# A change to a kernel

A Trainium2 kernel in raw Bass. Each change is traced through the code before it is run; then its result is given, and at the end why.

## The inputs

From the reference program:

~~~python
D_MODEL = 1024
BATCH = 1
SEQ = 1024
DEPTH = 2
DEC_BATCH = 8
DEC_SEQ = 4
PAST_LEN = 512
PAGE_SIZE = 128
HEAD_DIM = 128
N_MIXERS = 2
DIL_GROUPS = ((128, 1), (512, 4), (2048, 16))
N_GROUPS = len(DIL_GROUPS)
HEADS_PER_GROUP = 4
N_HEADS_A = N_GROUPS * HEADS_PER_GROUP
WIDTH_A_QKV = N_HEADS_A * HEAD_DIM
WIDTH_A_OUT = HEADS_PER_GROUP * HEAD_DIM
N_MEM = 256
MEM_HEADS = 4
WIDTH_MEM = MEM_HEADS * HEAD_DIM
N_HEADS_B = 8
WIDTH_B = N_HEADS_B * HEAD_DIM
CONV_W = 4
CHUNK = 64
BRANCH_A = WIDTH_A_OUT + WIDTH_MEM
BRANCH_B = WIDTH_B + WIDTH_MEM
IN_A = 3 * WIDTH_A_QKV + WIDTH_MEM + BRANCH_A
IN_B = 3 * WIDTH_B + 2 * N_HEADS_B + WIDTH_MEM + BRANCH_B
N_LAYERS_A = (DEPTH + 1) // 2
N_LAYERS_B = DEPTH // 2
N_BUCKETS = 32
MAX_EXACT = N_BUCKETS // 2
MAX_DIST = 2048
EPS = 1e-6
NEG = -1e30
SCALE = HEAD_DIM ** -0.5
kernel_name = 'dilated_swa_gated_delta_hybrid_step'
_drawn_inputs = setup_inputs
def setup_inputs(seed: int = 0) -> dict:
    key = jax.random.key(seed)
    ks = iter(jax.random.split(key, 32))
    def nrm(shape, scale):
        return jax.random.normal(next(ks), shape, jnp.float32) * scale
    def win(g):
        return (N_LAYERS_A, DEC_BATCH, min(DIL_GROUPS[g][0], PAST_LEN), HEADS_PER_GROUP, HEAD_DIM)
    mem_shape = (DEPTH, DEC_BATCH, N_MEM, MEM_HEADS, HEAD_DIM)
    dt = jnp.exp(jax.random.uniform(next(ks), (N_LAYERS_B, N_HEADS_B), jnp.float32,
                                    math.log(1e-3), math.log(1e-1)))
    return {
        'x_prompt': nrm((BATCH, SEQ, D_MODEL), 1.0),
        'x_sample': nrm((DEC_BATCH, DEC_SEQ, D_MODEL), 1.0),
        'cache_win_k0': nrm(win(0), 1.0),
        'cache_win_v0': nrm(win(0), 1.0),
        'cache_win_k1': nrm(win(1), 1.0),
        'cache_win_v1': nrm(win(1), 1.0),
        'cache_win_k2': nrm(win(2), 1.0),
        'cache_win_v2': nrm(win(2), 1.0),
        'state_conv': nrm((N_LAYERS_B, DEC_BATCH, CONV_W - 1, 3 * WIDTH_B), 1.0),
        'state_delta': nrm((N_LAYERS_B, DEC_BATCH, N_HEADS_B, HEAD_DIM, HEAD_DIM), 0.1),
        'cache_mem_k': nrm(mem_shape, 1.0),
        'cache_mem_v': nrm(mem_shape, 1.0),
        'mem_prompt': nrm((BATCH, N_MEM, D_MODEL), 1.0),
        'norm_w': 1.0 + nrm((DEPTH, D_MODEL), 0.02),
        'final_norm_w': 1.0 + nrm((D_MODEL,), 0.02),
        'rel_bias': nrm((N_BUCKETS, N_HEADS_A), 0.5),
        'w_in_a': nrm((N_LAYERS_A, D_MODEL, IN_A), D_MODEL ** -0.5),
        'w_out_a': nrm((N_LAYERS_A, BRANCH_A, D_MODEL), BRANCH_A ** -0.5),
        'w_in_b': nrm((N_LAYERS_B, D_MODEL, IN_B), D_MODEL ** -0.5),
        'conv_w': nrm((N_LAYERS_B, CONV_W, 3 * WIDTH_B), CONV_W ** -0.5),
        'a_log': jnp.log(jax.random.uniform(next(ks), (N_LAYERS_B, N_HEADS_B), jnp.float32, 1.0, 16.0)),
        'dt_bias': jnp.log(jnp.expm1(dt)),
        'o_norm_w': 1.0 + nrm((N_LAYERS_B, HEAD_DIM), 0.02),
        'w_out_b': nrm((N_LAYERS_B, BRANCH_B, D_MODEL), BRANCH_B ** -0.5),
        'w_mem_kv': nrm((DEPTH, D_MODEL, 2 * WIDTH_MEM), D_MODEL ** -0.5),
    }
def setup_inputs(seed=0):
    import zlib
    import numpy as np
    out = dict(_drawn_inputs(seed))
    spreads = {}
    factors = {}
    for name, (base, spread) in spreads.items():
        noise = np.random.default_rng([zlib.crc32(name.encode()), seed]).standard_normal(out[name].shape)
        drawn = base * np.exp(spread * noise) if base else spread * noise
        out[name] = jnp.asarray(drawn.astype(out[name].dtype))
    for name, factor in factors.items():
        out[name] = (out[name] * factor).astype(out[name].dtype)
    return out
~~~

## The kernel

This version passes the check below. Parts that the changes do not touch are left out, as marked.

~~~python
import math
from contextlib import ExitStack
import numpy as np
import concourse.bass as bass
from concourse import mybir
from concourse.alu_op_type import AluOpType as ALU
F32 = mybir.dt.float32
ACT = mybir.ActivationFunctionType
AX = mybir.AxisListType.X
P = 128
D = 1024
KD = D // P
SEQ = 1024
NT = SEQ // P
NB, DT = 8, 4
NS = NB * DT
TOK = SEQ + NS
E = 128
H = 4
# ... lines 20 to 23 left out
HB = 8
# ... lines 25 to 28 left out
NBUCKET = 32
EPS = 1e-6
NEG = -1e30
SCALE = E ** -0.5
OW = E + 2
RING = 4
# ... lines 35 to 45 left out
def shape_constants():
    y = np.arange(3 * P)
    toep = []
# ... lines 49 to 52 left out
    toep = np.stack(toep, 1)
# ... lines 54 to 64 left out
    unit = j // DT == i // DT
    mats = [np.eye(P), j <= i, np.ones((P, P)),
# ... lines 67 to 75 left out
    mats = np.stack([np.asarray(m, np.float32) for m in mats], 1)
# ... lines 77 to 80 left out
(M_SCUM, M_SONE, M_SGE, M_SGT, M_SBLK, M_HSEL) = range(M_LEV + LEVELS, M_LEV + LEVELS + 6)
NMATS = M_HSEL + 1
def after(eng, sem, value):
    if not isinstance(value, int) or value > 0:
        eng.wait_ge(sem, value)
class Chain:
    def __init__(self, nc, eng, name):
        self.eng, self.sem, self.n = eng, nc.alloc_semaphore(name), 0
# ... lines 89 to 103 left out
def build(nc, ins, outs):
    (x_prompt, x_sample, ck0, cv0, ck1, cv1, ck2, cv2, state_conv, state_delta, cmk, cmv, mem_prompt,
     norm_w, final_w, rel_bias, w_in_a, w_out_a, w_in_b, conv_w, a_log, dt_bias, o_norm_w, w_out_b,
     w_mem, c_toep, c_samp, c_mats) = ins
    (y_prompt, y_sample, pk0, pv0, pk1, pv1, pk2, pv2, p_conv, p_delta, p_mk, p_mv,
     sk0, sv0, sk1, sv1, sk2, sv2, s_conv, s_delta) = outs
    dram = lambda name, shape: nc.dram_tensor(name, shape, F32, kind="Internal").ap()
    x1 = dram("x1", [TOK, D])
    toep = dram("toep", [3 * H, P, 3 * P])
    sampb = dram("sampb", [H, 6, DT, P])
# ... lines 114 to 127 left out
    mats = take(NMATS, P)
    mat = lambda m: mats[:, m, :]
    ident = mat(M_ID)
    hT = take(KD, TOK)
    brT = take(12, TOK)
# ... lines 133 to 138 left out
    bias_s = take(6, P)
    stat = take(64)
    epsc = take(1)
    rbase = at[0]
    bank = [nc.alloc_psum_tensor(f"bank{i}", [P, 512], F32) for i in range(8)]
    copies = nc.alloc_semaphore("copies")
    stored = {n: nc.alloc_semaphore(f"stored_{n}") for n in (
        "mem", "kv", "new_rows", "state", "conv", "sample_states0", "sample_states1", "y0", "y1")}
    phase_sems = []
    def sem(name):
        phase_sems.append(nc.alloc_semaphore(name))
        return phase_sems[-1]
    def phase_over():
        nc.clear_and_free_semaphores(list(phase_sems))
        phase_sems.clear()
        nc.all_engine_barrier()
    halves = lambda b, w: b[:, :].rearrange("p (s c) -> p s c", c=w)
    b01 = None
    at[0] = rbase
    qkv = take(2, 3, TOK)
    vtok, ktok = take(NT, P), take(NT, P)
    sS, pr, pT = take(2, 256), take(2, 256), take(2, 256)
    b01 = take(2 * H, 256)
    b2 = take(H, P)
    mvh = take(2, P)
    ocomb = take(NT, P)
    wcomb = take(4, 3 * NT)
# ... lines 166 to 245 stand in the diff
        nn = [sum(t[1] for t in tiles[:n + 1]) for n in range(N)]
        src = lambda n: xn[:, n % 2] if tiles[n][1] else xs[:, n % 3]
# ... lines 248 to 257 stand in the diff
                    act.wait_ge(tr, 2 * n + 1)
# ... lines 259 to 264 stand in the diff
                        nc.scalar.activation(junk[0:rows], xs[0:rows, n % 3], ACT.Square,
                                             accum_out=stat[0:rows, n:n + 1]).then_inc(sq, 1)
                        act.wait_ge(sq, nn[n])
                        nc.scalar.activation(stat[0:rows, 16 + n:17 + n], stat[0:rows, n:n + 1], ACT.Sqrt,
                                             scale=1.0 / D, bias=epsc[0:rows]).then_inc(root, 1)
                    if n:
                        evacuate(n - 1)
                evacuate(N - 1)
# ... lines 273 to 284 stand in the diff
                        own(nc.vector.reciprocal(stat[0:rows, 32 + n:33 + n], stat[0:rows, 16 + n:17 + n]))
                        after(dve, tr, 2 * (n - 1))
                        nc.vector.scalar_tensor_tensor(out=xn[0:rows, n % 2], in0=xs[0:rows, n % 3],
                                                       scalar=stat[0:rows, 32 + n:33 + n], in1=wb[0:rows],
                                                       op0=ALU.mult, op1=ALU.mult).then_inc(normed, 1)
                    if n:
                        evacuate(n - 1)
# ... lines 292 to 297 stand in the diff
                    else:
# ... lines 299 to 318 left out
    norm_phase("in_", rbase, [(P, 1)] * NT + [(NS, 1), (P, 0), (P, 0)], load_in, norm_w[0], dest_in)
    phase_over()
    at[0] = rbase
# ... lines 322 to 332 stand in the diff
                for dst, src in ((p_mk, mk_tok), (p_mv, mv)):
                    sp.dma_start(dst[l, 0].rearrange("(c p) h e -> p c (h e)", p=P),
                                 src[:, 2 * l:2 * l + 2, :]).then_inc(mem_out, 16)
            sp.wait_ge(mem_out, 64)
        @block.tensor
        def _(pe):
            def turn(b):
                pe.wait_ge(mem_ev, b + 1)
                after(pe, mem_tev, b - 1)
                src = mkT[:, (b // 8) * H + b % 4, :] if b % 8 < 4 else vT_m[:, b % 2]
# ... lines 343 to 348 stand in the diff
                for k in range(KD):
                    i = nc.tensor.matmul(bank[b % 2][:, 0:NMEM], ring.slots[:, b % RING, k, :],
# ... lines 351 to 356 left out
        def _(act):
            for b in range(NMB):
                act.wait_ge(ring.used, b + 1)
                if b % 8 >= 4:
                    after(act, mem_tr, b - 1)
                dst = mkT[:, (b // 8) * H + b % 4, :] if b % 8 < 4 else vT_m[:, b % 2]
# ... lines 363 to 368 stand in the diff
                nc.vector.tensor_copy(dst, bank[2 + b % 2][:, 0:NMEM].rearrange("p (c e) -> p c e", e=E)
                                      ).then_inc(mem_tev, 1)
    phase_over()
    NSTAGE = 4 * H
    B0 = NMB
    w_a = w_in_a[0]
    ENT = (14, 14, 16, 12)
    EBASE = (0, 14, 28, 44, 56)
# ... lines 377 to 388 left out
    wide = lambda g, u: g == 3 or (g == 0 and u > 0) or (g == 1 and u >= 4)
    kprev = lambda g, u: u - 1 if g == 0 else u - 4
    (pj_done, pj_read, sc_done, sc_read, mx_done, p_done, p_norm, t_done, t_read, pv_done, o_read,
     og_out, og_in, comb_w, comb_e, comb_o) = (sem(n) for n in (
# ... lines 393 to 398 left out
    unit = lambda s, u: 8 * s + u
    with nc.Block() as block:
        @block.sync
        def _(sp):
# ... lines 403 to 407 left out
            for s in range(NSTAGE):
                h, g = s // 4, s % 4
                e0 = EBASE[g] + 56 * h
                if g < 3:
                    sp.wait_ge(t_read, e0 + (6, 6, 8)[g])
                    for src, dst in ((ktok, (pk0, pk1, pk2)[g]), (vtok, (pv0, pv1, pv2)[g])):
# ... lines 414 to 418 left out
                        else:
                            for r in range(2):
                                sp.dma_start(d.rearrange("(i a r) e -> r i a e", a=8, r=2)[r],
                                             src[64 * r:64 * r + 64, :, :]).then_inc(kv_out, 16)
# ... lines 423 to 440 left out
        def _(pe):
            def piece(s, j):
                i, part_ = j // 3, j % 3
                b = 3 * s + i
                if part_ == 0:
                    ring.wait(pe, B0 + b)
                after(pe, pj_read, 3 * b + part_ - 2)
                for k in range(KD):
                    rhs = hT[:, k, part_ * 512:(part_ + 1) * 512] if part_ < 2 else hT[:, k, SEQ:TOK]
                    dst = bank[part_][:, 0:rhs.shape[1]]
                    m = nc.tensor.matmul(dst, ring.slots[:, (B0 + b) % RING, k, :], rhs,
                                         start=k == 0, stop=k == KD - 1)
                m.then_inc(pj_done if part_ < 2 else ring.used, 1)
# ... lines 454 to 458 left out
            def scores(s, u):
# ... lines 460 to 464 left out
                elif wide(g, u):
                    c = 0
                    o = (u - 1) * P if g == 0 else u % 4
                    k = qkv[:, s % 2, 1, o:o + 256] if g == 0 else qkv[:, s % 2, 1, o:o + 1021:4]
# ... lines 469 to 477 stand in the diff
                else:
# ... lines 479 to 484 stand in the diff
                    w = pT[:, x % 2, c * P:(c + 1) * P]
                    if g == 3:
                        m = nc.tensor.matmul(oB[:, 0:P], mv[:, c, h * E:(h + 1) * E], w,
                                             start=c == cs[0], stop=c == 1)
# ... lines 489 to 491 left out
                m.then_inc(pv_done, 1)
            for j in range(9):
                piece(0, j)
            for s in range(NSTAGE):
                h, g = s // 4, s % 4
                more = s + 1 < NSTAGE
# ... lines 498 to 500 left out
                if g < 3:
                    e = EBASE[g] + 56 * h
                    for t in range(4):
                        turn(e + t, [(c, permuted(qkv[:, s % 2, 2], g, 2 * t + c)) for c in range(2)])
                    for t, us in enumerate(((6, 7), (4, 5)) if g == 0 else ((4, 5), (6, 7)) if g == 1 else
# ... lines 506 to 516 stand in the diff
                    for t in range(4):
                        turn(EBASE[3] + 56 * h + 8 + t, [(c, ocomb[:, 2 * t + c, :]) for c in range(2)])
        @block.scalar
        def _(act):
            def piece(s, j):
# ... lines 522 to 527 left out
                if part_ < 2:
                    act.wait_ge(pj_done, 2 * b + part_ + 1)
                    src, dst = bank[part_][:, :], qkv[:, s % 2, i, part_ * 512:(part_ + 1) * 512]
                    if g == 2:
                        src = src.rearrange("e (i r) -> e i r", r=16)
                        dst = qkv[:, s % 2, i, 0:SEQ].rearrange("e (r i) -> e i r", r=16)[:, 32 * part_:32 * part_ + 32]
                else:
                    act.wait_ge(ring.used, B0 + b + 1)
                    src = bank[2][:, 0:NS]
# ... lines 537 to 540 left out
                nc.scalar.activation(dst, src, ACT.Silu if g == 3 and i else ACT.Copy).then_inc(pj_read, 1)
            def exps(s, u):
                g, x = s % 4, unit(s, u)
                c = 0 if wide(g, u) else P
                act.wait_ge(mx_done, x + 1)
                if g == 3:
                    nm, l = stat[:, u:u + 1], stat[:, 8 + u:9 + u]
                    after(act, p_norm, 8 * (s // 4) + u - 7)
                else:
                    o = ow if g else og[0]
                    nm, l = o[:, u, E:E + 1], o[:, u, E + 1:E + 2]
                nc.scalar.activation(pr[:, x % 2, c:256], sS[:, x % 2, c:256], ACT.Exp, bias=nm,
                                     accum_out=l).then_inc(p_done, 1)
            for j in range(9):
                piece(0, j)
            for s in range(NSTAGE):
                more = s + 1 < NSTAGE
# ... lines 558 to 574 stand in the diff
            def top(s, u):
                g, x, h = s % 4, unit(s, u), s // 4
                c = 0 if wide(g, u) else P
# ... lines 578 to 581 left out
                else:
                    bias = b2[:, h, :] if g == 2 else b01[:, g * H + h, c:256]
                    i = nc.vector.scalar_tensor_tensor(out=sS[:, x % 2, c:256], in0=sB[x % 2][:, c:256], scalar=SCALE,
                                                       in1=bias, op0=ALU.mult, op1=ALU.add)
                i.then_inc(sc_read, 1)
# ... lines 587 to 602 stand in the diff
                                                qkv[:, s % 2, 2, u * P:(u + 1) * P], ALU.mult)
# ... lines 604 to 626 left out
            for s in range(NSTAGE):
# ... lines 628 to 638 left out
                    after(dve, og_out, 16 * 4 * h)
# ... lines 640 to 648 stand in the diff
                        e = EBASE[3] + 56 * h + 8 + t
                        dve.wait_ge(t_done, e + 1)
                        nc.vector.tensor_tensor(brT[:, h, t * 256:(t + 1) * 256], tB[e % 2][:, 0:256],
                                                qkv[:, s % 2, 1, t * 256:(t + 1) * 256], ALU.mult).then_inc(t_read, 1)
        @block.gpsimd
# ... lines 654 to 659 stand in the diff
                own(nc.gpsimd.tensor_tensor(ocomb[:, :, :], og[0][:, :, 0:E], w(0), ALU.mult))
                own(nc.gpsimd.tensor_tensor(og[1][:, :, 0:E], og[1][:, :, 0:E], w(1), ALU.mult))
                own(nc.gpsimd.tensor_tensor(og[2][:, :, 0:E], og[2][:, :, 0:E], w(2), ALU.mult))
                own(nc.gpsimd.tensor_tensor(ocomb[:, :, :], ocomb[:, :, :], og[1][:, :, 0:E], ALU.add))
                nc.gpsimd.tensor_tensor(ocomb[:, :, :], ocomb[:, :, :], og[2][:, :, 0:E], ALU.add).then_inc(comb_o, 1)
    phase_over()
    def sample_attention(tag, kcache, vcache, nset, q_of, bias, out_of, new, base):
        at[0] = base
        NC = 6
        N = NB * len(kcache)
# ... lines 670 to 678 left out
        ld = [sem(f"{tag}cache_loaded{i}") for i in range(NC)]
        (ktd, kta, ktv, std, stc, srow, smx, sexp, sn, ptd, pta, ptv, nd, nev, vd, od, ob) = (
            sem(f"{tag}{n}") for n in ("keys_turned", "keys_read_act", "keys_read_dve", "scores", "scores_copied",
# ... lines 682 to 684 left out
        outd = stored["new_rows"]
# ... lines 686 to 689 left out
        with nc.Block() as block:
            @block.sync
            def _(sp):
                for j in range(2 * N):
                    b, c = tile_of(j % N)
                    src, _, _ = (kcache if j < N else vcache)[c]
# ... lines 696 to 701 left out
                if new:
                    sp.wait_ge(nev, 2)
                    for src, dsts in ((kn, (sk0, sk1, sk2)), (vn, (sv0, sv1, sv2))):
# ... lines 705 to 715 stand in the diff
                    b, c = tile_of(i)
                    _, g, ts = kcache[c]
                    if i % 2:
                        pe.wait_ge(ktv, i // 2 + 1)
                    else:
                        pe.wait_ge(kta, i // 2 + 1)
                    for h in range(H):
                        cs = cols(h, b, ts)
                        x = nc.tensor.matmul(bank[2][:, g * P + cs.start:g * P + cs.stop],
                                             kT[:, i % 2, h * P:(h + 1) * P], q_of(g)[:, cs], start=True, stop=True)
                    x.then_inc(std, 1)
# ... lines 727 to 760 left out
                for i in range(N):
# ... lines 762 to 765 left out
                    for h in range(H):
                        cs = cols(h, b, ts)
# ... lines 768 to 777 left out
            def _(act):
                for i in range(0, N, 2):
                    act.wait_ge(ktd, i + 1)
                    if i >= 2:
                        act.wait_ge(std, i - 1)
                    nc.scalar.copy(kT[:, 0, :], bank[0][:, :]).then_inc(kta, 1)
                act.wait_ge(smx, 1)
                nc.scalar.activation(S[:, :, :].rearrange("p a b -> p (a b)"), S[:, :, :].rearrange("p a b -> p (a b)"),
                                     ACT.Exp, bias=m[:, 0:1], scale=1.0, accum_out=m[:, 1:2]).then_inc(sexp, 1)
# ... lines 787 to 855 left out
        (w_in, yd, ya, sq, root, nm, tr, eva, evv, xout) = (sem(f"{tag}{n}") for n in (
            "norm_w_in", "y_done", "y_added", "squared", "root", "normed", "turned", "read_act", "read_dve",
            "stream_out"))
# ... lines 859 to 1000 left out
        def _(sp):
            sp.dma_start(wba, w_in_b[0][:, 3 * WB:3 * WB + 2 * HB].rearrange("(k p) c -> p k c", p=P)).then_inc(gin, 16)
            sp.dma_start(ad[:, 0, :], a_log.to_broadcast([P, HB])).then_inc(gin, 16)
            sp.dma_start(ad[:, 1, :], dt_bias.to_broadcast([P, HB])).then_inc(gin, 16)
            sp.dma_start(wrow, conv_w[0].rearrange("w (b p) -> (w b) p", p=P)).then_inc(gin, 16)
            sp.dma_start(crow, state_conv[0].rearrange("b w c -> (b w) c")).then_inc(gin, 16)
            with nc.allow_non_contiguous_dma(reason="128 words, once"):
                sp.dma_start(onw, o_norm_w.rearrange("a e -> e a")).then_inc(gin, 16)
# ... lines 1009 to 1029 left out
        def _(act):
            act.wait_ge(gin, 96)
            nc.scalar.activation(ad[:, 0, :], ad[:, 0, :], ACT.Exp)
            act.wait_ge(gev, 1)
            nc.scalar.activation(gt[2], gt[1], ACT.Exp, scale=-1.0).then_inc(ge, 1)
            act.wait_ge(ge, 1)
            nc.scalar.activation(gt[3], gt[2], ACT.Ln, bias=1.0).then_inc(ge, 1)
            act.wait_ge(gev, 3)
            nc.scalar.activation(beta, lbeta, ACT.Exp)
            nc.scalar.activation(eg, gc, ACT.Exp)
            nc.scalar.activation(egl, gl, ACT.Exp)
            nc.scalar.activation(eglu, eglu, ACT.Exp)
            nc.scalar.activation(ekd, ekd, ACT.Exp).then_inc(ge, 1)
# ... lines 1043 to 1089 left out
    GR = ((0, 4), (4, 8))
# ... lines 1091 to 1134 left out
    with nc.Block() as block:
        @block.sync
        def _(sp):
            def state_away(h):
                readout(sp, h, f"su{NT - 1}")
                sp.dma_start(p_delta[0, 0, h], S[:, 0, :]).then_inc(s_out, 16)
            for b in range(3 * HB):
                h, i = b // 3, b % 3
                c = i * WB + h * P
                ring.load(sp, B1 + b, w_b[:, c:c + P])
                if i == 1 and h >= 2:
                    state_away(h - 2)
            for h in range(HB - 2, HB):
                state_away(h)
            sp.wait_ge(s_out, 16 * HB)
        @block.tensor
        def _(pe):
            def piece(h, j):
                i, part_ = j // 3, j % 3
                b = 3 * h + i
                if part_ == 0:
                    ring.wait(pe, B1 + b)
                after(pe, pr_, NPB * h + j - 2)
                for k in range(KD):
                    rhs = hT[:, k, part_ * 512:(part_ + 1) * 512] if part_ < 2 else hT[:, k, SEQ:TOK]
                    m = nc.tensor.matmul(bank[part_][:, 0:rhs.shape[1]], ring.slots[:, (B1 + b) % RING, k, :], rhs,
                                         start=k == 0, stop=k == KD - 1)
                m.then_inc(pd if part_ < 2 else ring.used, 1)
# ... lines 1163 to 1180 left out
            for h in range(HB):
                q, k_, v = (qkvT[:, h % 2, i, :] for i in range(3))
                more = h + 1 < HB
# ... lines 1184 to 1231 left out
        def _(act):
            def piece(h, j):
# ... lines 1234 to 1257 left out
            for h in range(HB):
                more = h + 1 < HB
# ... lines 1260 to 1295 left out
        def _(dve):
# ... lines 1297 to 1322 left out
            for h in range(HB):
# ... lines 1324 to 1337 left out
                for gr in range(2):
                    cs = slice(*GR[gr])
                    for name, buf, m in (("rl", LT, M_GT), ("ra", AT, M_GE)):
                        b = left(dve, h, f"{name}{gr}")
                        nc.vector.tensor_tensor(buf[:, cs, :], bk(b), wide4(mat(m)), ALU.add).then_inc(rd_dve, 1)
# ... lines 1343 to 1346 left out
                    for t, (name, buf) in enumerate((("kk", LT), ("qk", AT))):
                        dve.wait_ge(exd, 4 * h + 2 * gr + t + 1)
                        b = left(dve, h, f"{name}{gr}")
                        nc.vector.tensor_tensor(buf[:, cs, :], buf[:, cs, :], bk(b), ALU.mult).then_inc(rd_dve, 1)
                for gr in range(2):
                    cs = slice(*GR[gr])
                    readout(dve, h, f"kk{gr}")
                    own(nc.vector.tensor_tensor(MT[:, cs, :], LT[:, cs, :], wide4(mat(M_LEV)), ALU.mult))
                    nc.vector.tensor_tensor(MT[:, cs, :], wide4(ident), MT[:, cs, :], ALU.subtract).then_inc(mt0, 1)
# ... lines 1356 to 1369 left out
                for c in range(NT):
                    b = left(dve, h, f"ks{c}")
                    nc.vector.scalar_tensor_tensor(out=r_sb[:, c % 2, :], in0=b[:, 0:P], scalar=w[:, NC_, c:c + 1],
                                                   in1=vb[:, c, :], op0=ALU.mult, op1=ALU.add).then_inc(rd_dve, 1)
                    b = left(dve, h, f"av{c}")
                    readout(dve, h, f"qs{c}")
                    nc.vector.tensor_tensor(o_sb[:, c, :], b[:, 0:P], t1[:, c % 2, :], ALU.add).then_inc(rd_dve, 1)
                    b = left(dve, h, f"su{c}")
                    nc.vector.scalar_tensor_tensor(out=S[:, (c + 1) % 2, :], in0=S[:, c % 2, :], scalar=egl[:, col(c, h)],
                                                   in1=b[:, 0:P], op0=ALU.mult, op1=ALU.add).then_inc(rd_dve, 1)
# ... lines 1380 to 1385 left out
        @block.gpsimd
# ... lines 1387 to 1392 stand in the diff
                if h == 0:
# ... lines 1394 to 1416 left out
                nc.gpsimd.tensor_tensor(o_sb[:, :, :], o_sb[:, :, :],
                                        hd[:, h % 2, SO, :].unsqueeze(2).to_broadcast([P, NT, P]), ALU.mult).then_inc(onm, 1)
# ... lines 1419 to 1427 left out
    (p2, pr2d, sc2, scr2, mx2, ex2, nm2, tn2, tr2, pv2, or2, zo2, nct, ncr) = (sem(f"m_{n}") for n in (
        "piece_done", "piece_read", "scores", "scores_read", "max", "exp", "normed", "turned", "turned_read",
# ... lines 1430 to 1435 stand in the diff
        return w_b[:, c:c + P]
    with nc.Block() as block:
        @block.sync
        def _(sp):
            for s in range(H):
                for i in range(4):
                    ring.load(sp, B2 + 4 * s + i, cols2(s, i))
            sp.wait_ge(ncr, 6)
            sp.dma_start(p_conv[0, 0].rearrange("w (b p) -> w b p", p=P), conv_rows[0:3]).then_inc(nco, 16)
            sp.dma_start(s_conv[0].rearrange("b w (k p) -> (b w) k p", p=P), conv_rows[3:27]).then_inc(nco, 16)
            sp.wait_ge(nco, 32)
        @block.tensor
        def _(pe):
            def piece(s, j):
                i, part_ = j // 3, j % 3
                b = 4 * s + i
                if part_ == 0:
                    ring.wait(pe, B2 + b)
                after(pe, pr2d, 3 * b + part_ - 2)
                for k in range(KD):
                    rhs = hT[:, k, part_ * 512:(part_ + 1) * 512] if part_ < 2 else hT[:, k, SEQ:TOK]
# ... lines 1457 to 1469 stand in the diff
                    m = nc.tensor.matmul(bank[7][:, 0:P], mv[:, 2 + c, s * E:(s + 1) * E], pT2[:, x % 2, c * P:(c + 1) * P],
                                         start=c == 0, stop=c == 1)
                m.then_inc(pv2, 1)
            for j in range(NP2):
# ... lines 1474 to 1480 left out
            for s in range(H):
# ... lines 1482 to 1499 stand in the diff
                i, part_ = j // 3, j % 3
                b = 4 * s + i
                src = bank[part_][:, 0:512 if part_ < 2 else NS]
# ... lines 1503 to 1506 left out
                cs = slice(part_ * 512, (part_ + 1) * 512)
# ... lines 1508 to 1513 left out
                else:
                    if part_ == 0:
                        after(act, zo2, 2 * (s - 2) + i - 1)
                    dst = zo[:, s % 2, i - 2, cs] if part_ < 2 else zs[:, 2 * s + i - 2, :]
                nc.scalar.activation(dst, src, ACT.Silu if i else ACT.Copy).then_inc(pr2d, 1)
            for j in range(NP2):
                piece(0, j)
# ... lines 1521 to 1536 stand in the diff
            for t in range(6):
# ... lines 1538 to 1551 stand in the diff
            for s in range(H):
                dve.wait_ge(pr2d, NP2 * s + 6)
                for u in range(8):
# ... lines 1555 to 1558 left out
                                            ALU.mult).then_inc(scr2, 1)
# ... lines 1560 to 1566 stand in the diff
            for s in range(H):
                for i in range(2):
                    pool.wait_ge(pr2d, NP2 * s + 3 * (i + 3))
                    v = brT[:, 2 * s + i, 0:SEQ]
                    nc.gpsimd.tensor_tensor(v, v, zo[:, s % 2, i, 0:SEQ], ALU.mult).then_inc(zo2, 1)
# ... lines 1572 to 1583 left out
    ld3 = [sem(f"d_states_in{i}") for i in range(3)]
    (dsq, dpe, ddv, dac, du, dks, dsu, dsv, dvx) = (sem(f"d_{n}") for n in (
# ... lines 1586 to 1781 left out
        def _(sp):
            sp.wait_ge(copies, 16 * NCOPY)
# ... lines 1784 to 1806 left out
~~~

## The check

Each version is built for the chip and then run in the instruction-level simulator with its race detector on. The run must end, and the outputs must be finite and agree with the reference within bounds. A version can fail by a data race, a semaphore race, a deadlock, NaN or inf, wrong values, a read of memory that it has not written, or a refusal by the build. The simulator fills memory that was never written with NaN and refuses most reads of bytes that still belong to an earlier tile. The race detector takes semaphore waits and drains, with what follows from them, as order. Queue order serves between TensorE's matmuls and transposes, except in the row-tile case below; on another engine it does not order a compute instruction's write after an earlier compute instruction's read, whatever the distance. It also counts as data races, when nothing orders them, two engines on one PSUM bank and 32-partition quadrant, reads included; two matmuls from different row tiles of one tiling mode into one bank and quadrant; and two Pool instructions in which different Q7 cores both read or both write the same 16 partitions, the cores being counted from each operand's start partition. A wait on an engine's compute instruction covers its earlier compute instructions. Most reads of SBUF or PSUM bytes last written under another tensor's name are refused, padding included.

## Change 1, to the kernel above

~~~diff
--- before.py
+++ after.py
@@ -166,80 +166,23 @@
     endA = at[0]
     og = [brT[:, 8 + g, 0:NT * OW].rearrange("p (a b) -> p a b", b=OW) for g in range(3)]
     ow = brT[:, 11, 0:NT * OW].rearrange("p (a b) -> p a b", b=OW)
-    c_tp = qkv[0:33, 0, 0:2, :].rearrange("p a b -> p (a b)")[:, 0:9 * P]
-    c_sp = qkv[0:33, 1, :, :].rearrange("p a b -> p (a b)")[:, 0:24 * P]
-    trow = vtok[0:H, :, :].rearrange("p a b -> p (a b)")
-    relx = pr[0:33, 0, 0:12]
+    tabs_in = brT[0:33, 4:8, :].rearrange("p a b -> p (a b)")
+    c_tp, c_sp = tabs_in[:, 0:9 * P], tabs_in[:, 9 * P:33 * P]
+    relx = brT[0:33, 8, 0:12]
     tr_t = take(9, P)[0:H]
     tr_s = take(24, P)[0:H]
-    const_in, rel_in, rel_set = sem("const_in"), sem("rel_in"), sem("rel_set")
-    tab_mm, tab_row, tab_out, tab_in = sem("tab_mm"), sem("tab_row"), sem("tab_out"), sem("tab_in")
-    b2_set, eps_set, bs_done = sem("b2_set"), sem("eps_set"), sem("bs_done")
-    NCOPY = 6
-    with nc.Block() as block:
-        @block.sync
-        def _(sp):
-            sp.dma_start(mats[:, :, :], c_mats.rearrange("p (m c) -> p m c", c=P)).then_inc(const_in, 16)
-            sp.dma_start(c_tp, c_toep).then_inc(const_in, 16)
-            sp.dma_start(c_sp, c_samp).then_inc(const_in, 16)
-            sp.wait_ge(rel_set, 1)
-            sp.dma_start(relx[0:NBUCKET, :], rel_bias).then_inc(rel_in, 16)
-            sp.wait_ge(tab_row, 9)
-            for g in range(3):
-                sp.dma_start(toep[g * H:(g + 1) * H],
-                             tr_t[:, 3 * g:3 * g + 3, :].rearrange("h a b -> h (a b)").unsqueeze(1)
-                             .to_broadcast([H, P, 3 * P])).then_inc(tab_out, 16)
-            sp.dma_start(sampb.rearrange("h g t c -> h (g t) c"), tr_s).then_inc(tab_out, 16)
-            sp.wait_ge(tab_out, 64)
-            sp.wait_ge(b2_set, 1)
-            sp.dma_start(b01[:, :, :], bass.AP(toep.tensor, P - 1, [[3 * P - 1, P], [P * 3 * P, 2 * H], [1, 256]])
-                         ).then_inc(tab_in, 16)
-            for r in range(2):
-                sp.dma_start(b2[64 * r:64 * r + 64, :, 64 * r:64 * r + 64],
-                             bass.AP(toep.tensor, 2 * H * P * 3 * P + 63,
-                                     [[3 * P - 1, 64], [P * 3 * P, H], [1, 64]])).then_inc(tab_in, 16)
-            for h in range(H):
-                for b in range(NB):
-                    sp.dma_start(bias_s[h * NS + b * DT:h * NS + (b + 1) * DT],
-                                 sampb[h].rearrange("g t c -> t g c")).then_inc(tab_in, 16)
-            sp.wait_ge(tab_in, 16 * 35)
-        @block.gpsimd
-        def _(pool):
-            for src, dst, n, drop in ((ck1, sk1, 512, DT), (cv1, sv1, 512, DT), (ck2, sk2, 512, 0),
-                                      (cv2, sv2, 512, 0), (ck0, sk0, 128, DT), (cv0, sv0, 128, DT)):
-                pool.dma_start(dst[0, :, 0:n - drop].rearrange("b t h e -> b (t h e)"),
-                               src[0, :, drop:n].rearrange("b t h e -> b (t h e)")).then_inc(copies, 16)
-        @block.vector
-        def _(dve):
-            nc.vector.memset(relx, NEG).then_inc(rel_set, 1)
-            nc.vector.memset(epsc, EPS).then_inc(eps_set, 1)
-            nc.vector.memset(b2[:, :, :], NEG).then_inc(b2_set, 1)
-            for m in range(9):
-                dve.wait_ge(tab_mm, m + 1)
-                n = 3 * P if m < 3 else 512
-                dst = tr_t[:, 3 * m:3 * m + 3, :] if m < 3 else tr_s[:, 4 * (m - 3):4 * (m - 3) + 4, :]
-                nc.vector.tensor_copy(dst.rearrange("h a b -> h (a b)"),
-                                      bank[m % 8][0:H, 0:n]).then_inc(tab_row, 1)
-            dve.wait_ge(tab_in, 16 * 35)
-            for g in range(3):
-                nc.vector.tensor_tensor(bias_s[:, 2 * g + 1, :], bias_s[:, 2 * g + 1, :], mat(M_SBLK),
-                                        ALU.add).then_inc(bs_done, 1)
-        @block.tensor
-        def _(pe):
-            pe.wait_ge(const_in, 48)
-            pe.wait_ge(rel_in, 16)
-            for m in range(9):
-                g = m if m < 3 else (m - 3) // 2
-                rhs = c_tp[:, m * 3 * P:(m + 1) * 3 * P] if m < 3 else c_sp[:, (m - 3) * 512:(m - 2) * 512]
-                if m == 8:
-                    pe.wait_ge(tab_row, 1)
-                nc.tensor.matmul(bank[m % 8][0:H, 0:rhs.shape[1]], relx[:, g * H:(g + 1) * H], rhs,
-                                 start=True, stop=True).then_inc(tab_mm, 1)
-    phase_over()
+    const_in, tab_in = nc.alloc_semaphore("const_in"), nc.alloc_semaphore("tab_in")
+    NTAB = 3 + H * NB
+    def copy_cache(pool, src, dst, n, drop):
+        for b in range(0, NB, 2):
+            pool.dma_start(dst[0, b:b + 2, 0:n - drop].rearrange("b t h e -> b (t h e)"),
+                           src[0, b:b + 2, drop:n].rearrange("b t h e -> b (t h e)")).then_inc(copies, 16)
+    NCOPY = 6 * NB // 2
     def norm_phase(tag, base, tiles, load, weight, dest):
         at[0] = base
         xs, xn, wb, junk = take(3, D), take(2, D), take(D), take(D)
         loaded = [sem(f"{tag}x_loaded{i}") for i in range(3)]
+        eps_set = sem(f"{tag}eps_set")
         w_in, sq, root, normed, moved, tr, ev_a, ev_v = (sem(f"{tag}{n}") for n in (
             "w_in", "sq", "root", "normed", "moved", "tr", "ev_a", "ev_v"))
         N = len(tiles)
@@ -248,10 +191,14 @@
         with nc.Block() as block:
             @block.sync
             def _(sp):
+                sp.dma_start(mats[:, 0:1, :], c_mats[:, 0:P].rearrange("p (m c) -> p m c", c=P)).then_inc(w_in, 16)
                 sp.dma_start(wb, weight.unsqueeze(0).to_broadcast([P, D])).then_inc(w_in, 16)
                 for n, (rows, _) in enumerate(tiles):
                     after(sp, tr, 2 * (n - 2))
                     sp.dma_start(xs[0:rows, n % 3], load(n)).then_inc(loaded[n % 3], 16)
+                sp.dma_start(mats[:, 1:, :], c_mats[:, P:].rearrange("p (m c) -> p m c", c=P)).then_inc(const_in, 16)
+                sp.dma_start(c_tp, c_toep).then_inc(const_in, 16)
+                sp.dma_start(c_sp, c_samp).then_inc(const_in, 16)
             @block.scalar
             def _(act):
                 def evacuate(n):
@@ -259,6 +206,7 @@
                     r = tiles[n][0]
                     nc.scalar.copy(dest(n, 0), bank[2 * (n % 2)][:, 0:4 * r].rearrange("p (k r) -> p k r", r=r)
                                    ).then_inc(ev_a, 1)
+                act.wait_ge(eps_set, 1)
                 for n, (rows, norm) in enumerate(tiles):
                     if norm:
                         act.wait_ge(loaded[n % 3], 16 * (n // 3 + 1))
@@ -273,12 +221,13 @@
             @block.vector
             def _(dve):
                 own = Chain(nc, dve, f"{tag}dve")
+                nc.vector.memset(epsc, EPS).then_inc(eps_set, 1)
                 def evacuate(n):
                     dve.wait_ge(tr, 2 * n + 2)
                     r = tiles[n][0]
                     nc.vector.tensor_copy(dest(n, 4), bank[2 * (n % 2) + 1][:, 0:4 * r]
                                           .rearrange("p (k r) -> p k r", r=r)).then_inc(ev_v, 1)
-                dve.wait_ge(w_in, 16)
+                dve.wait_ge(w_in, 32)
                 for n, (rows, norm) in enumerate(tiles):
                     if norm:
                         dve.wait_ge(root, nn[n])
@@ -292,6 +241,7 @@
                 evacuate(N - 1)
             @block.tensor
             def _(pe):
+                pe.wait_ge(w_in, 32)
                 for n, (rows, norm) in enumerate(tiles):
                     if norm:
                         pe.wait_ge(normed, nn[n])
@@ -322,11 +272,36 @@
     vT_m, mk_tok = take(2, NMEM), take(4, H * E)
     mem_ev, mem_tr, mem_tev = (sem(n) for n in ("mem_ev", "mem_tr", "mem_tev"))
     mem_out = stored["mem"]
+    rel_in, rel_set, tab_mm, tab_row, tab_out, b2_set = (sem(n) for n in (
+        "rel_in", "rel_set", "table_mm", "table_row", "table_out", "b2_set"))
     NMB = 16
+    def table_dmas(sp):
+        sp.wait_ge(tab_row, 9)
+        for g in range(3):
+            sp.dma_start(toep[g * H:(g + 1) * H],
+                         tr_t[:, 3 * g:3 * g + 3, :].rearrange("h a b -> h (a b)").unsqueeze(1)
+                         .to_broadcast([H, P, 3 * P])).then_inc(tab_out, 16)
+        sp.dma_start(sampb.rearrange("h g t c -> h (g t) c"), tr_s).then_inc(tab_out, 16)
+        sp.wait_ge(tab_out, 64)
+        sp.wait_ge(b2_set, 1)
+        sp.dma_start(b01[:, :, :], bass.AP(toep.tensor, P - 1, [[3 * P - 1, P], [P * 3 * P, 2 * H], [1, 256]])
+                     ).then_inc(tab_in, 16)
+        for r in range(2):
+            sp.dma_start(b2[64 * r:64 * r + 64, :, 64 * r:64 * r + 64],
+                         bass.AP(toep.tensor, 2 * H * P * 3 * P + 63,
+                                 [[3 * P - 1, 64], [P * 3 * P, H], [1, 64]])).then_inc(tab_in, 16)
+        for h in range(H):
+            for b in range(NB):
+                sp.dma_start(bias_s[h * NS + b * DT:h * NS + (b + 1) * DT],
+                             sampb[h].rearrange("g t c -> t g c")).then_inc(tab_in, 16)
     with nc.Block() as block:
         @block.sync
         def _(sp):
+            sp.wait_ge(rel_set, 1)
+            sp.dma_start(relx[0:NBUCKET, :], rel_bias).then_inc(rel_in, 16)
             for b in range(NMB):
+                if b == RING:
+                    table_dmas(sp)
                 ring.load(sp, b, w_mem[b // 8][:, (b % 8) * P:(b % 8 + 1) * P])
             for l in range(2):
                 sp.wait_ge(mem_tev, 8 * (l + 1))
@@ -343,6 +318,14 @@
                 for c in range(2):
                     i = nc.tensor.transpose(bank[2 + b % 2][:, c * P:(c + 1) * P], src[:, c * P:(c + 1) * P], ident)
                 i.then_inc(mem_tr, 1)
+            pe.wait_ge(const_in, 48)
+            pe.wait_ge(rel_in, 16)
+            for m in range(9):
+                g = m if m < 3 else (m - 3) // 2
+                rhs = c_tp[:, m * 3 * P:(m + 1) * 3 * P] if m < 3 else c_sp[:, (m - 3) * 512:(m - 2) * 512]
+                after(pe, tab_row, m - 3)
+                nc.tensor.matmul(bank[4 + m % 4][0:H, 0:rhs.shape[1]], relx[:, g * H:(g + 1) * H], rhs,
+                                 start=True, stop=True).then_inc(tab_mm, 1)
             for b in range(NMB):
                 ring.wait(pe, b)
                 after(pe, mem_ev, b - 1)
@@ -363,6 +346,14 @@
                 nc.scalar.copy(dst, bank[b % 2][:, 0:NMEM]).then_inc(mem_ev, 1)
         @block.vector
         def _(dve):
+            nc.vector.memset(relx, NEG).then_inc(rel_set, 1)
+            nc.vector.memset(b2[:, :, :], NEG).then_inc(b2_set, 1)
+            for m in range(9):
+                dve.wait_ge(tab_mm, m + 1)
+                n = 3 * P if m < 3 else 512
+                dst = tr_t[:, 3 * m:3 * m + 3, :] if m < 3 else tr_s[:, 4 * (m - 3):4 * (m - 3) + 4, :]
+                nc.vector.tensor_copy(dst.rearrange("h a b -> h (a b)"),
+                                      bank[4 + m % 4][0:H, 0:n]).then_inc(tab_row, 1)
             for b in range(NMB):
                 dve.wait_ge(mem_tr, b + 1)
                 dst = (mk_tok if b % 8 < 4 else mv)[:, 2 * (b // 8):2 * (b // 8) + 2, (b % 4) * E:(b % 4 + 1) * E]
@@ -469,9 +460,8 @@
                 else:
                     c, k = P, permuted(qkv[:, s % 2, 1], g, u)
                 nc.tensor.matmul(sB[x % 2][:, c:256], q, k, start=True, stop=True).then_inc(sc_done, 1)
-            def values(s, u):
-                g, x = s % 4, unit(s, u)
-                h = s // 4
+            def turn_probs(s, u):
+                g, x, h = s % 4, unit(s, u), s // 4
                 e = EBASE[g] + 56 * h + ENT[g] - (8 if g < 3 else 12) + u
                 if g == 3:
                     pe.wait_ge(p_norm, 8 * h + u + 1)
@@ -479,6 +469,10 @@
                     pe.wait_ge(p_done, x + 1)
                 cs = (0, 1) if wide(g, u) else (1,)
                 turn(e, [(c, pr[:, x % 2, c * P:(c + 1) * P]) for c in cs])
+            def values(s, u):
+                g, x, h = s % 4, unit(s, u), s // 4
+                e = EBASE[g] + 56 * h + ENT[g] - (8 if g < 3 else 12) + u
+                cs = (0, 1) if wide(g, u) else (1,)
                 pe.wait_ge(t_read, e + 1)
                 after(pe, o_read, x)
                 for c in cs:
@@ -506,11 +500,14 @@
                                            ((0, 1), (2, 3), (4, 5), (6, 7))):
                         turn(e + 4 + t, [(c, permuted(qkv[:, s % 2, 1], g, us[c])) for c in range(2)])
                 for u in range(8):
+                    scores(s, u)
+                    if u:
+                        turn_probs(s, u - 1)
                     if more:
                         piece(s + 1, u + 1)
-                    scores(s, u)
                     if u:
                         values(s, u - 1)
+                turn_probs(s, 7)
                 values(s, 7)
                 if g == 3:
                     pe.wait_ge(comb_o, h + 1)
@@ -558,17 +555,20 @@
                 if more:
                     piece(s + 1, 0)
                 for u in range(8):
-                    if more:
-                        piece(s + 1, u + 1)
+                    if unit(s, u) >= 2:
+                        act.wait_ge(pv_done, unit(s, u) - 1)
+                    exps(s, u)
                     if s % 4 == 3 and u == 4:
                         act.wait_ge(comb_w, s // 4 * 2 + 1)
                         nc.scalar.activation(wcomb[:, 1, :], wcomb[:, 0, :], ACT.Exp).then_inc(comb_e, 1)
-                    if unit(s, u) >= 2:
-                        act.wait_ge(pv_done, unit(s, u) - 1)
-                    exps(s, u)
+                    if more:
+                        piece(s + 1, u + 1)
         @block.vector
         def _(dve):
             own = Chain(nc, dve, "dve_a")
+            dve.wait_ge(tab_in, 16 * NTAB)
+            for g in range(3):
+                own(nc.vector.tensor_tensor(bias_s[:, 2 * g + 1, :], bias_s[:, 2 * g + 1, :], mat(M_SBLK), ALU.add))
             def turned(e, dst, w=256, lo=0):
                 dve.wait_ge(t_done, e + 1)
                 nc.vector.tensor_copy(dst, tB[e % 2][:, lo:lo + w]).then_inc(t_read, 1)
@@ -587,16 +587,20 @@
                 dve.wait_ge(sc_read, x + 1)
                 nm = stat[:, u:u + 1] if g == 3 else (ow if g else og[0])[:, u, E:E + 1]
                 nc.vector.reduce_max(nm, sS[:, x % 2, c:256], axis=AX, negate=True).then_inc(mx_done, 1)
-            def outputs(s, u):
+            def normed(s, u):
                 g, x, h = s % 4, unit(s, u), s // 4
-                e = EBASE[g] + 56 * h + ENT[g] - (8 if g < 3 else 12) + u
                 if g == 3:
                     dve.wait_ge(p_done, x + 1)
                     own(nc.vector.reciprocal(stat[:, 16 + u:17 + u], stat[:, 8 + u:9 + u]))
                     nc.vector.tensor_scalar(pr[:, x % 2, :], pr[:, x % 2, :], stat[:, 16 + u:17 + u], None,
                                             ALU.mult).then_inc(p_norm, 1)
+            def probs_turned(s, u):
+                g, x, h = s % 4, unit(s, u), s // 4
+                e = EBASE[g] + 56 * h + ENT[g] - (8 if g < 3 else 12) + u
                 c = 0 if wide(g, u) else P
                 turned(e, pT[:, x % 2, c:256], 256 - c, c)
+            def outputs(s, u):
+                g, x, h = s % 4, unit(s, u), s // 4
                 dve.wait_ge(pv_done, x + 1)
                 if g == 3:
                     i = nc.vector.tensor_tensor(brT[:, H + h, u * P:(u + 1) * P], oB[:, 0:P],
@@ -640,9 +644,13 @@
                 for u in range(8):
                     top(s, u)
                     if u:
+                        probs_turned(s, u - 1)
+                    normed(s, u)
+                    if u:
                         outputs(s, u - 1)
                     if g == 3 and u == 4:
                         weights(h)
+                probs_turned(s, 7)
                 outputs(s, 7)
                 if g == 3:
                     for t in range(4):
@@ -654,6 +662,8 @@
         def _(pool):
             own = Chain(nc, pool, "pool_a")
             for h in range(H):
+                copy_cache(pool, *((ck1, sk1, 512, DT), (cv1, sv1, 512, DT), (ck0, sk0, 128, DT),
+                                   (cv0, sv0, 128, DT))[h])
                 pool.wait_ge(comb_w, 2 * h + 2)
                 after(pool, t_read, EBASE[4] * h)
                 w = lambda g: wcomb[:, 2, g * NT:(g + 1) * NT].unsqueeze(2).to_broadcast([P, NT, E])
@@ -705,11 +715,9 @@
                         for g in range(3):
                             n = dsts[g].shape[2]
                             for h in range(H):
-                                for b in range(NB):
-                                    sp.dma_start(dsts[g][0, b, n - DT:n, h, :],
-                                                 src[h * NS + b * DT:h * NS + (b + 1) * DT, g, :]
-                                                 ).then_inc(outd, 16)
-                    sp.wait_ge(outd, 16 * 6 * H * NB)
+                                sp.dma_start(dsts[g][0, :, n - DT:n, h, :], src[h * NS:(h + 1) * NS, g, :]
+                                             ).then_inc(outd, 16)
+                    sp.wait_ge(outd, 16 * 6 * H)
             @block.tensor
             def _(pe):
                 def scores(i):
@@ -1387,6 +1395,8 @@
         def _(pool):
             own = Chain(nc, pool, "b_pool")
             own(nc.gpsimd.memset(xpad[:, :, 0:CW - 1], 0.0))
+            copy_cache(pool, ck2, sk2, 512, 0)
+            copy_cache(pool, cv2, sv2, 512, 0)
             for h in range(HB):
                 after(pool, s_out, 16 * h)
                 nc.gpsimd.memset(S[:, 0, :], 0.0).then_inc(szero, 1) if h == 0 else None
@@ -1430,6 +1440,7 @@
         "values", "values_read", "gated", "conv_turned", "conv_read"))
     nco = stored["conv"]
     NP2 = 12
+    beside = lambda u: range(u + u // 2, u + 1 + (u + 1) // 2)
     def cols2(s, i):
         c = 3 * WB + 2 * HB
         c += (s * P, H * E + (HB + s) * P, H * E + 2 * s * P, H * E + (2 * s + 1) * P)[i]
@@ -1457,13 +1468,15 @@
                     m = nc.tensor.matmul(bank[part_][:, 0:rhs.shape[1]], ring.slots[:, (B2 + b) % RING, k, :], rhs,
                                          start=k == 0, stop=k == KD - 1)
                 m.then_inc(p2 if part_ < 2 else ring.used, 1)
-            def values(s, u):
+            def turn_probs(s, u):
                 x = 8 * s + u
                 pe.wait_ge(nm2, x + 1)
                 after(pe, tr2, x - 1)
                 for c in range(2):
                     m = nc.tensor.transpose(bank[5 + x % 2][:, c * P:(c + 1) * P], pr2[:, x % 2, c * P:(c + 1) * P], ident)
                 m.then_inc(tn2, 1)
+            def values(s, u):
+                x = 8 * s + u
                 pe.wait_ge(tr2, x + 1)
                 after(pe, or2, x)
                 for c in range(2):
@@ -1482,18 +1495,19 @@
                 more = s + 1 < H
                 pe.wait_ge(pr2d, NP2 * (s + 1))
                 for u in range(8):
-                    if more:
-                        piece(s + 1, u)
                     x = 8 * s + u
                     after(pe, scr2, x - 1)
                     nc.tensor.matmul(bank[3 + x % 2][:, 0:256], mq[:, s % 2, u * P:(u + 1) * P], mkT[:, H + s, :],
                                      start=True, stop=True).then_inc(sc2, 1)
                     if u:
+                        turn_probs(s, u - 1)
+                    if more:
+                        for j in beside(u):
+                            piece(s + 1, j)
+                    if u:
                         values(s, u - 1)
+                turn_probs(s, 7)
                 values(s, 7)
-                if more:
-                    for j in range(8, NP2):
-                        piece(s + 1, j)
         @block.scalar
         def _(act):
             def piece(s, j):
@@ -1521,16 +1535,14 @@
             for s in range(H):
                 more = s + 1 < H
                 for u in range(8):
-                    if more:
-                        piece(s + 1, u)
                     x = 8 * s + u
                     act.wait_ge(mx2, x + 1)
                     after(act, pv2, x - 1)
                     nc.scalar.activation(pr2[:, x % 2, :], sS2[:, x % 2, :], ACT.Exp, bias=st2[:, u:u + 1],
                                          accum_out=st2[:, 8 + u:9 + u]).then_inc(ex2, 1)
-                if more:
-                    for j in range(8, NP2):
-                        piece(s + 1, j)
+                    if more:
+                        for j in beside(u):
+                            piece(s + 1, j)
         @block.vector
         def _(dve):
             own = Chain(nc, dve, "m_dve")
@@ -1538,14 +1550,18 @@
                 dve.wait_ge(nct, t + 1)
                 nc.vector.tensor_copy(conv_rows[:, 4 * t:4 * t + 4, :].rearrange("p a b -> p (a b)"),
                                       bank[5 + t % 2][0:27, :]).then_inc(ncr, 1)
-            def outputs(s, u):
+            def normed(s, u):
                 x = 8 * s + u
                 dve.wait_ge(ex2, x + 1)
                 own(nc.vector.reciprocal(st2[:, 16 + u:17 + u], st2[:, 8 + u:9 + u]))
                 nc.vector.tensor_scalar(pr2[:, x % 2, :], pr2[:, x % 2, :], st2[:, 16 + u:17 + u], None,
                                         ALU.mult).then_inc(nm2, 1)
+            def turned(s, u):
+                x = 8 * s + u
                 dve.wait_ge(tn2, x + 1)
                 nc.vector.tensor_copy(pT2[:, x % 2, :], bank[5 + x % 2][:, 0:256]).then_inc(tr2, 1)
+            def outputs(s, u):
+                x = 8 * s + u
                 dve.wait_ge(pv2, x + 1)
                 nc.vector.tensor_tensor(brT[:, HB + s, u * P:(u + 1) * P], bank[7][:, 0:P],
                                         zm[:, s % 2, u * P:(u + 1) * P], ALU.mult).then_inc(or2, 1)
@@ -1560,7 +1576,11 @@
                     dve.wait_ge(scr2, x + 1)
                     nc.vector.reduce_max(st2[:, u:u + 1], sS2[:, x % 2, :], axis=AX, negate=True).then_inc(mx2, 1)
                     if u:
+                        turned(s, u - 1)
+                    normed(s, u)
+                    if u:
                         outputs(s, u - 1)
+                turned(s, 7)
                 outputs(s, 7)
         @block.gpsimd
         def _(pool):
~~~

### Trace

1. Hunks in order.
   - Setup: the table block is removed. `tabs_in` is brT rows 0:33, slots 4..7; `relx` is slot 8. `const_in` and `tab_in` become lasting semaphores; `copy_cache` issues batch pairs; NCOPY = 24.
   - norm_phase: `eps_set`, an identity DMA on `w_in` (now 32), three `const_in` DMAs.
   - Mem phase: `table_dmas`, nine table matmuls on banks 4..7, memsets and nine copies on DVE.
   - Phase A: `values` splits into `turn_probs`/`values`, `outputs` into `normed`/`probs_turned`/`outputs`. `piece` moves later on PE and ACT. DVE waits for `tab_in`; Pool issues copies.
   - sample_attention: the new-row DMAs lose the b loop.
   - Delta phase: Pool copies ck2 and cv2.
   - Memory phase of layer B: the same splits, with `beside`.

2. Sizes. TOK = 1056, so four brT slots hold 4224 words, which is 9·128 + 24·128 = 33·128. `c_tp` and `c_sp` fit exactly, and slot 8 is separate. Do they overlap the transposed memory rows made by the norm phase? `dest_in` is left out, so that cannot be told.

3. Layout from rbase. qkv takes 6336, vtok and ktok bring 8384, and sS, pr, pT bring 9920. b01 ends at 11968 and b2 at 12480. norm_phase takes 7·1024 = 7168; the mem phase takes 512 + 2048 = 2560. Neither reaches b01, b2 or the tr rows past endA, so filling b01 during the mem phase hits nothing printed.

4. Norm waits. The removed block set `mats` and `epsc`. Identity is now in the first `w_in` DMA, and PE has `pe.wait_ge(w_in, 32)`. `epsc` is set by DVE, and ACT has `act.wait_ge(eps_set, 1)` before its Sqrt. Both `w_in` DMAs are required by the value 32, so no partial count can satisfy it. `const_in` is not in phase_sems, so its DMAs may outlive the phase.

5. Mem tables. DVE memsets relx, SP waits `rel_set` and loads 32 rows; row 32 keeps NEG. PE waits `const_in` 48 and `rel_in` 16. For m = 4, bank 4 is reused after `tab_row` 1; m = 8 waits for 5. The ordinary mem work uses banks 0..3. Could SP stall the tables at b = 4? It waits `tab_row` 9, which needs only PE's first nine matmuls and DVE's copies, and neither waits on the ring there. Then come 64 on `tab_out`, then `b2_set`.

6. tab_in. 1 + 2 + 32 = 35 = NTAB, and DVE waits 560 at the head of phase A, before any read of b01, b2 or bias_s. M_SBLK follows from `const_in` through PE, DVE, SP and `tab_in`. bias_s's later readers stand past a phase barrier.

7. Phase A, g = 3, unit x. DVE runs top(u), probs_turned(u-1), normed(u), outputs(u-1). Does normed(u) form a cycle? It needs exps(u), which needs `pv_done` x-1, that is values(u-2). PE issues that in trip u-1, after piece(s+1,u). That needs probs_turned(u-2), already done in DVE trip u-1, and outputs(u-3), done in trip u-2. The piece waits only for the piece three before it. No cycle there.

8. Trip u = 4. DVE's normed(4) precedes weights(h). ACT now does exps(4) before `act.wait_ge(comb_w, ...)`, so p_done arrives. outputs(3) needs values(3), after piece 5, which needs piece 2 read; ACT has read up to piece 4. `weights` is then reached. Last trip: ACT's piece 8 follows exps(7); PE issues piece 8 before turn_probs(7), so neither holds the other.

9. Buffers in phase A. pr[x%2] is rewritten by exps(x) after values(x-2). probs_turned(u-1) overwrites pT last read by values(u-3), and outputs(u-3) waited on its `pv_done`. sS at top(u) was read by exps(u-2); the `t_done` seen in probs_turned(u-2) follows it. tB order by e is unchanged. Hidden waits in ACT's `piece` now come after more waits, never fewer.

10. Copies. Four DMAs for each of six caches is 24, matching `16 * NCOPY`. Pool indexes four tuples by h = 0..3; the last two caches go in the delta phase. Copies end at n-drop; for caches 0 and 1 the new rows begin at n-DT. sk2 is copied to 512, and its new rows lie past the copy only if its length is 516, which the past of 512 plus 4 gives.

11. New rows. `dsts[g][0, :, n - DT:n, h, :]` is [8, 4, 128]; `src[h * NS:(h + 1) * NS, g, :]` is [32, 128]. Element counts agree at 4096 and b-major order matches the old rows h·32 + b·4 + t. Every other printed DMA gives both sides one shape. If the builder demands equal shapes, this is a refusal. If the SBUF side were written [8,4,128], partitions would be stepped in a later dim, which the Trainium skill, "DMA: Bandwidth & Descriptors", says mis-addresses. As written, though, the source is a plain 32-partition pattern with partitions in dim 0 only; it is the DRAM side that is split, which is free. No printed line decides shape equality. The count 2·3·4 = 24 matches `16 * 6 * H`.

12. Layer B memory phase. `beside` gives {0},{1,2},{3},{4,5},{6},{7,8},{9},{10,11}: all twelve once. Trip 7's pieces 10 and 11 need 7 and 8, read by ACT in trip 5. Piece 3 writes zm; it formerly followed exps(2), and in trip 2 it still does. That exps waits `pv2` 8s+1, so PE had passed `or2` 8s and zm of stage s-1 has been read. normed(u) needs exps(u), which needs values(u-2), which needs turned(u-2) and outputs(u-3), all earlier on DVE. Banks 5 and 6 after the conv turns: `nm2` follows the conv copies on DVE.

13. Weighing. The waits, counts and bank reuse traced hold together. The riskiest new access is the 8×4 new-row DMA against 32 source partitions: order and count agree, but the acceptance of unequal shapes is not shown by a printed line. Second is brT slots 4..8 beside the unseen memory transpose. No fault follows from the printed code, so the forecast is a pass, with a refusal by the build as the main alternative.

Verdict before the run: it passes the check (chance of passing: 66 in 100).

### Result

The version passed the check.

## Why change 1 passed

A near version deadlocked:

~~~text
DeadlockException: Deadlock detected!
simulate(): machine quiescent with 23 timeline(s) still parked — deadlock:
  core 0 I-1703: parked on SemWait { wait: SyncWait { sync_type: semaphore, id: 123, ant_name: Some("probs_normed"), wait_mode: sem_ge_imm, wait_value: Some(5), wait_reg: None }, receive_overhead_ns: 12 }
  core 0 I-3986: parked on SemWait { wait: SyncWait { sync_type: semaphore, id: 131, ant_name: Some("group_weights"), wait_mode: sem_ge_imm, wait_value: Some(1), wait_reg: None }, receive_overhead_ns: 8 }
[cut]
~~~

From that version to this one:

~~~diff
--- before.py
+++ after.py
@@ -556,10 +556,10 @@
                     piece(s + 1, 0)
                 for u in range(8):
+                    if unit(s, u) >= 2:
+                        act.wait_ge(pv_done, unit(s, u) - 1)
+                    exps(s, u)
                     if s % 4 == 3 and u == 4:
                         act.wait_ge(comb_w, s // 4 * 2 + 1)
                         nc.scalar.activation(wcomb[:, 1, :], wcomb[:, 0, :], ACT.Exp).then_inc(comb_e, 1)
-                    if unit(s, u) >= 2:
-                        act.wait_ge(pv_done, unit(s, u) - 1)
-                    exps(s, u)
                     if more:
                         piece(s + 1, u + 1)
~~~

It holds mainly because of the order in ACT's trip u == 4 of stages with `s % 4 == 3`. DVE now runs `normed(s, u)` before `weights(h)`, and `normed` begins with `dve.wait_ge(p_done, x + 1)`. At s = 3, u = 4, x is 28, so DVE needs 29 on `p_done`, and only `exps(3, 4)` supplies the last one. In the passing version `exps(s, u)` precedes `act.wait_ge(comb_w, s // 4 * 2 + 1)`, so `p_done` arrives, DVE passes `normed` and `outputs(3, 3)`, and `weights` can raise `comb_w`.

The near version put the `comb_w` wait first. Its message fits: "group_weights" at 1 is likely ACT, since 3 // 4 * 2 + 1 = 1. "probs_normed" at 5 is likely PE in `turn_probs(3, 4)`, since 8 * 0 + 4 + 1 = 5. DVE's own wait is in the cut part, so DVE on `p_done` is inferred. The engine names do not appear in the message.

The rule comes from the code: a wait may not stand ahead of the instruction that the awaited engine needs first. In the kernel before the change, that DVE wait sat in `outputs`, run for u - 1, so at u = 4 `weights` needed only `exps(3, 3)`.

On a chip. No chip run of this version is shown, and a pass in the simulator leaves that open.

The trace in hindsight. The forecast was right. Step 8 decided it: `exps(4)` comes before the `comb_w` wait, so `p_done` arrives and `weights` is reached.

Step 7 is false in "The piece waits only for the piece three before it". A piece with `part_ == 0` also runs `ring.wait(pe, B0 + b)`; among pieces 1 to 8 those are 3 and 6. The ring feed on SP stands in left-out lines, so that edge was not traced.

The pass settles that the new-row DMA with [8, 4, 128] against [32, 128] builds and gives right rows, and that the tables in brT slots 4 to 8 are intact. Step 10's length of 516 and step 2's `dest_in` rested on left-out lines. Step 13 named the DMA as riskiest; the near run shows the `comb_w` order was a real edge.

To carry over. When a software pipeline is re-staggered so that one engine's wait moves a trip earlier, check each one-off cross-engine wait in the loop, here `comb_w` at u == 4, against what the signalling engine must now receive first from the waiting engine.
